# A change to a kernel

A Trainium2 kernel in Tile for eight cores. Each change is traced through the code before it is run; then its result is given, and at the end why.

## The inputs

From the reference program:

~~~python
D_MODEL = 2048
BATCH = 1
SEQ = 512
DEPTH = 1
CTX_LEN = 256
GRID_W = 64
D_MIX = D_MODEL
W_CONV = D_MIX // 2
W_LRU = D_MIX - W_CONV
N_CONV_GROUPS = 16
N_LRU_HEADS = 16
LRU_HEAD_DIM = W_LRU // N_LRU_HEADS
CONV_A_WIDTH = 3
CONV_A_LEFT = 1
CONV_B_WIDTH = 4
CONV_B_LEFT = 2
LRU_C = 8.0
N_DIR = 2
D_IN_PROJ = 4 * W_CONV + 2 * W_LRU
EPS = 1e-6
kernel_name = "hybrid_conv_rglru_parallel_heads_dit"
_drawn_inputs = setup_float32
def setup_float32(seed: int = 0) -> dict:
    key = jax.random.key(0)
    ks = jax.random.split(key, 20)
    f = jnp.float32
    nrm = lambda k, s, sc: jax.random.normal(k, s, f) * sc
    a0 = jax.random.uniform(ks[17], (DEPTH, N_DIR, W_LRU), f, 0.9, 0.999)
    s = a0 ** (1.0 / LRU_C)
    lru_lambda = jnp.log(s) - jnp.log1p(-s)
    return {
        "x": nrm(ks[0], (BATCH, SEQ, D_MODEL), 1.0),
        "c": nrm(ks[1], (BATCH, D_MODEL), 1.0),
        "ctx": nrm(ks[2], (BATCH, CTX_LEN, D_MODEL), 1.0),
        "c_ctx": nrm(ks[3], (D_MODEL,), 1.0),
        "norm_g": 1.0 + nrm(ks[4], (DEPTH, D_MODEL), 0.02),
        "w_ada": nrm(ks[5], (DEPTH, D_MODEL, 3 * D_MODEL), 0.5 * D_MODEL ** -0.5),
        "b_ada": nrm(ks[6], (DEPTH, 3 * D_MODEL), 0.02),
        "w_in": nrm(ks[7], (DEPTH, D_MODEL, D_IN_PROJ), D_MODEL ** -0.5),
        "w_conv_a": nrm(ks[8], (DEPTH, CONV_A_WIDTH, W_CONV), CONV_A_WIDTH ** -0.5),
        "w_conv_b": nrm(ks[9], (DEPTH, CONV_B_WIDTH, W_LRU), CONV_B_WIDTH ** -0.5),
        "b_conv_b": nrm(ks[10], (DEPTH, W_LRU), 0.02),
        "lru_wa": nrm(ks[11], (DEPTH, N_DIR, N_LRU_HEADS, LRU_HEAD_DIM, LRU_HEAD_DIM), LRU_HEAD_DIM ** -0.5),
        "lru_ba": nrm(ks[12], (DEPTH, N_DIR, W_LRU), 0.02),
        "lru_wx": nrm(ks[13], (DEPTH, N_DIR, N_LRU_HEADS, LRU_HEAD_DIM, LRU_HEAD_DIM), LRU_HEAD_DIM ** -0.5),
        "lru_bx": nrm(ks[14], (DEPTH, N_DIR, W_LRU), 0.02),
        "lru_lambda": lru_lambda,
        "w_out": nrm(ks[15], (DEPTH, D_MIX, D_MODEL), D_MIX ** -0.5),
        "final_g": 1.0 + nrm(ks[16], (D_MODEL,), 0.02),
    }
def setup_float32(seed=0):
    import zlib
    import numpy as np
    out = dict(_drawn_inputs(seed))
    spreads = {}
    factors = {'norm_g': 5.216,
     'lru_ba': 200.0,
     'lru_bx': 200.0,
     'final_g': 22.976,
     'ctx': 48.584,
     'c_ctx': 64.0,
     'b_conv_b': 64.0,
     'lru_lambda': 24.328,
     'w_conv_b': 7.345,
     'lru_wa': 8.0,
     'lru_wx': 8.0}
    for name, (base, spread) in spreads.items():
        noise = np.random.default_rng([zlib.crc32(name.encode()), seed]).standard_normal(out[name].shape)
        drawn = base * np.exp(spread * noise) if base else spread * noise
        out[name] = __import__('jax').numpy.asarray(drawn.astype(out[name].dtype))
    for name, factor in factors.items():
        out[name] = (out[name] * factor).astype(out[name].dtype)
    return out
def setup_inputs():
    return {k: jnp.asarray(v).astype(jnp.bfloat16) for k, v in setup_float32(0).items()}
~~~

## The kernel

This version passes the check below. Lines that stand in the diff are not repeated here, as marked.

~~~python
import concourse.bass as bass
from concourse import mybir
from concourse.libnrt import CoreAddress, get_dma_mask_from_physical, logical_to_physical_core_id
from concourse.masks import make_identity
from concourse.replica_groups import get_cc_xor_peer_info
BF = mybir.dt.bfloat16
F32 = mybir.dt.float32
ACT = mybir.ActivationFunctionType
ALU = mybir.AluOpType
ALL = ("core_a", "core_b", "hbm")
COLS = ("hbm", "core_a", "core_b")
GROUPS = [list(range(8))]
EPS = 1e-6
POOL = [mybir.EngineType.Pool]
def input_shard_spec():
    return {
        "x": (None, None, "hbm"),
        "ctx": (None, None, "hbm"),
        "norm_g": (None, COLS),
        "w_in": (None, "hbm", None),
        "w_conv_a": (None, None, ALL),
        "w_conv_b": (None, None, ALL),
        "b_conv_b": (None, ALL),
        "lru_wa": (None, None, ALL, None, None),
        "lru_wx": (None, None, ALL, None, None),
        "lru_ba": (None, None, ALL),
        "lru_bx": (None, None, ALL),
        "lru_lambda": (None, None, ALL),
        "w_out": (None, None, COLS),
        "final_g": (COLS,),
    }
def physical(arm, rank):
    return logical_to_physical_core_id(arm.logical - arm.logical % 8 + rank, arm.node_id_4)
def kernel(tc, ins, outs):
    nc = tc.nc
    out = outs[0]
    with (
        tc.sbuf_pool(name="sb", bufs=1) as sb,
        tc.psum_pool(name="ps", bufs=1) as ps,
        tc.manual_schedule(),
    ):
        V, A, G, T = nc.vector, nc.scalar, nc.gpsimd, nc.tensor
        dma = nc.sync.dma_start
        def after(inst, other):
            tc.add_manual_dep(
                inst.ins, other.ins.name, mybir.DependencyInfo(mybir.DependencyClass.Sync, mybir.DependencyReason.DATA), reason="pace the loads"
            )
            return inst
        xt = [sb.tile([128, 1024], BF, name=f"xt{i}") for i in range(6)]
        crow = sb.tile([128, 2, 16], BF, name="crow")
        def xload(i):
            src = ins["x"][0, 128 * i : 128 * i + 128, :] if i < 4 else ins["ctx"][0, 128 * i - 512 : 128 * i - 384, :]
            return dma(out=xt[i][:], in_=src)
        wssf = sb.tile([128, 16, 2, 129], F32, name="wss")
        wss = wssf[:].bitcast(BF)
        rfinf = wssf[:].rearrange("p k s c -> p (k s) c")
        rfin = rfinf.bitcast(BF)
        rss = sb.tile([128, 6], F32, name="rss")
        allS = sb.tile([128, 8, 4], F32, name="allS")
# ... lines 60 to 77 stand in the diff
        pidT = T.partition_id()
        own = (pidT % 2) * 128
        oth = 128 - own
        colT = (pidT // 2) * 256
        pidV = V.partition_id()
        halfV = pidV % 2
        colV = halfV * 8 + (pidV // 2) * 2
        with tc.collective(
            replica_groups=GROUPS,
# ... lines 87 to 92 stand in the diff
                    cc.remote_dma(dst, src, remote_sem=cc.sems[sem], pid=peer.peer_pid, routing_id=peer.peer_routing_id, dma_engine_mask=peer.peer_dma_mask)
                cc.wait_inc(cc.sems[sem], 16, acquire=[dst])
            def allgather(dst, src, sem):
                inc = cc.remote_dma_broadcast_einops(dst, src, remote_sem=cc.sems[sem], repeat="R p f -> S p R f")
                cc.wait_inc(cc.sems[sem], inc, acquire=[dst])
            ident = sb.tile([128, 128], BF, name="ident")
# ... lines 99 to 170 stand in the diff
            dma(out=prow2[4:6, :], in_=ins["lru_lambda"][0])
# ... lines 172 to 445 stand in the diff
            sqo = sb.tile([128, 256], BF, name="sqo")
            po = [ps.tile([128, 256], F32, name=f"po{i}", tag="A", bufs=4) for i in range(4)]
            def out_b(i):
                T.matmul(po[i][:], ident[:], xt[i][:, bass.ds(colT, 256)], start=True, stop=False)
                for r in range(8):
                    T.matmul(po[i][:], yall[1][:, r, 128 * i : 128 * i + 128], wout[:, 8 + r, :], start=False, stop=False)
            def out_a(i):
                for r in range(8):
                    T.matmul(po[i][:], yall[0][:, r, 128 * i : 128 * i + 128], wout[:, r, :], start=False, stop=(r == 7))
            tot = sb.tile([128, 4], F32, name="tot")
            fin = [sb.tile([128, 8, 256], BF, name=f"fin{i}", tag=f"win{(4, 5, 3, 1)[i]}") for i in range(4)]
            def ship(i):
                A.activation(sqo[:], po[i][:], ACT.Square, accum_out=osbf[:, i, 128:129])
                V.tensor_mul(osb[:, i, 0:256], po[i][:], fgb[:])
                for arm in tc.SwitchCoreId(POOL, n=128):
                    me = arm.logical % 8
                    dst = physical(arm, 0)
                    addr = CoreAddress.from_physical(dst)
                    slot = (me % 2) * 4 + me // 2
                    cc.remote_dma(
                        rfinf[:, 8 * i + slot, :],
                        osbf[:, i, :],
                        remote_sem=cc.sems[15 + i],
                        pid=addr.pnc,
                        routing_id=addr.rid,
                        dma_engine_mask=get_dma_mask_from_physical(physical(arm, me), dst),
                    )
                    if me == 0:
                        total = sum(bin(get_dma_mask_from_physical(physical(arm, r), dst)).count("1") for r in range(8))
                        cc.wait_inc(cc.sems[15 + i], total, acquire=[rfinf[:, 8 * i : 8 * i + 8, :]])
            def finish(i, between=None):
                V.tensor_reduce(
                    tot[:, i : i + 1], rfinf[:, 8 * i : 8 * i + 8, 128:129].rearrange("p a b -> p (a b)"), axis=mybir.AxisListType.X, op=ALU.add
                )
                A.activation(tot[:, i : i + 1], tot[:, i : i + 1], ACT.Sqrt, scale=1.0 / 2048, bias=eps[:])
                if between is not None:
                    ship(between)
                V.reciprocal(tot[:, i : i + 1], tot[:, i : i + 1])
                for e in range(2):
                    V.tensor_scalar_mul(fin[i][:, 4 * e : 4 * e + 4, :], rfin[:, 8 * i + 4 * e : 8 * i + 4 * e + 4, 0:256], tot[:, i : i + 1])
                    dma(out=out[0, 128 * i : 128 * i + 128, 1024 * e : 1024 * e + 1024], in_=fin[i][:, 4 * e : 4 * e + 4, :].rearrange("p a b -> p (a b)"))
            out_b(0)
            out_b(1)
            out_a(0)
            ship(0)
            out_a(1)
            ship(1)
            out_b(2)
            out_a(2)
            finish(0, 2)
            out_b(3)
            out_a(3)
            finish(1, 3)
            finish(2)
            finish(3)
~~~

## The check

Each version is built for the chip and then run in the instruction-level simulator with its race detector on. The run must end, and the outputs must be finite and agree with the reference within bounds. A version can fail by a data race, a semaphore race, a deadlock, NaN or inf, wrong values, a read of memory that it has not written, or a refusal by the build. The simulator fills memory that was never written with NaN and refuses most reads of bytes that still belong to an earlier tile. Tile gives a tile its slot at its first write; tiles of one tag take their slots in the order in which the code first writes them, while other ready work may be reordered; a deadlock over slots is found when the kernel is built.

## Change 1, to the kernel above

~~~diff
--- before.py
+++ after.py
@@ -60,18 +60,19 @@
         allH = sb.tile([128, 8, 4], F32, name="allH")
         rv_ = {s: sb.tile([128, 512], BF, name=f"rv{s}") for s in range(6)}
         rvc = sb.tile([128, 256], BF, name="rvc")
-        rbias = sb.tile([128, 4], F32, name="rbias")
+        rbias = sb.tile([128, 2], F32, name="rbias")
         yall = [sb.tile([128, 8, 512], BF, name="yall0"), sb.tile([128, 8, 512], BF, name="yall1")]
         G.memset(wssf[:, :, :, 128:129], 0.0)
         xload(0)
-        A.dma_start(out=crow[:, 0, :], in_=ins["c"][0, :].rearrange("(p k) -> p k", k=16))
+        dma(out=crow[:, 0, :], in_=ins["c"][0, :].rearrange("(p k) -> p k", k=16))
         xload(1)
-        A.dma_start(out=crow[:, 1, :], in_=ins["c_ctx"][:].rearrange("(p k) -> p k", k=16))
+        dma(out=crow[:, 1, :], in_=ins["c_ctx"][:].rearrange("(p k) -> p k", k=16))
+        adav = ins["w_ada"][0, :, :].rearrange("(p k) c -> p k c", k=16)
+        def adaload(eng, col, s, h):
+            return eng.dma_start(out=wss[:, 8 * h : 8 * h + 8, s, 0:256], in_=adav[:, 8 * h : 8 * h + 8, bass.ds(col + 2048 * s, 256)])
+        pidA = A.partition_id()
+        colA = (pidA % 2) * 1024 + (pidA // 2) * 256
         prow = sb.tile([50, 128], BF, name="prow")
-        A.dma_start(out=prow[0:2, :], in_=ins["norm_g"][0, :].rearrange("(j p) -> j p", p=128))
-        A.dma_start(out=prow[2:50, :], in_=ins["b_ada"][0, :].rearrange("(j p) -> j p", p=128))
-        xload(2)
-        xload(3)
         pid = nc.sync.partition_id()
         jS = pid // 2
         colS = (pid % 2) * 1024 + jS * 256
@@ -87,6 +88,12 @@
             shared_outs=[t[:] for t in (rss, allS, allH, rvc, rbias, *yall, *rv_.values(), wssf)],
             sems=20,
         ) as cc:
+            adaload(A, colA, 1, 0)
+            adaload(A, colA, 1, 1)
+            xload(2)
+            xload(3)
+            A.dma_start(out=prow[0:2, :], in_=ins["norm_g"][0, :].rearrange("(j p) -> j p", p=128))
+            A.dma_start(out=prow[2:50, :], in_=ins["b_ada"][0, :].rearrange("(j p) -> j p", p=128))
             def pair_send(dst, src, sem):
                 for arm in tc.SwitchCoreId(POOL, n=128):
                     peer = get_cc_xor_peer_info(arm.logical, 1, node_id_4=arm.node_id_4)
@@ -99,72 +106,115 @@
             make_identity(nc, ident[:])
             eps = sb.tile([128, 1], F32, name="eps")
             G.memset(eps[:], EPS)
+            ones = sb.tile([128, 128], BF, name="ones")
+            G.memset(ones[:], 1.0)
             wbd = sb.tile([128, 2, 2, 128], BF, name="wbd")
             G.memset(wbd[:], 0.0)
             vl = sb.tile([128, 8, 67], F32, name="vl")
-            vc = sb.tile([128, 259], F32, name="vc")
+            vc = sb.tile([128, 259], BF, name="vc")
             G.memset(vl[:], 0.0)
             G.memset(vc[:], 0.0)
             onesp = sb.tile([128, 67], F32, name="onesp")
             G.memset(onesp[:], 0.0)
             G.memset(onesp[:, 2:66], 1.0)
-            ones = sb.tile([128, 128], BF, name="ones")
-            G.memset(ones[:], 1.0)
             cu = sb.tile([128, 8, 66], BF, name="cu")
             G.memset(cu[:], 0.0)
             junk = sb.tile([128, 1], F32, name="junk")
-            adav = ins["w_ada"][0, :, :].rearrange("(p k) c -> p k c", k=16)
-            def adaload(s, h):
-                return dma(out=wss[:, 8 * h : 8 * h + 8, s, 0:256], in_=adav[:, 8 * h : 8 * h + 8, bass.ds(colS + 2048 * s, 256)])
-            adaload(1, 0)
-            adaload(1, 1)
+            sqa = sb.tile([128, 1024], BF, name="sqa")
+            sqv = sb.tile([128, 1024], BF, name="sqv")
             ss = sb.tile([128, 6], F32, name="ss")
             rs = sb.tile([128, 6], F32, name="rs")
-            xh = [sb.tile([128, 1024], BF, name=f"xh{i}") for i in range(6)]
+            xh = [sb.tile([128, 1024], BF, name=f"xh{i}") for i in range(2)]
             def sumsq(i):
                 if i % 2 == 0:
-                    return A.activation(xh[i][:], xt[i][:], ACT.Square, accum_out=ss[:, i : i + 1])
-                return V.scalar_tensor_tensor(xh[i][:], xt[i][:], 1.0, xt[i][:], op0=ALU.mult, op1=ALU.mult, accum_out=ss[:, i : i + 1])
-            def rstd(lo, hi, on_act, between=None):
-                V.tensor_add(rs[:, lo:hi], ss[:, lo:hi], rss[:, lo:hi])
-                A.activation(rs[:, lo:hi], rs[:, lo:hi], ACT.Sqrt, scale=1.0 / 2048, bias=eps[:])
-                V.reciprocal(rs[:, lo:hi], rs[:, lo:hi])
-                for i in range(lo, hi):
-                    if i in on_act:
-                        A.activation(xh[i][:], xt[i][:], ACT.Identity, scale=rs[:, i : i + 1])
-                    else:
-                        V.tensor_scalar_mul(xh[i][:], xt[i][:], rs[:, i : i + 1])
-                    if i == lo + 1 and between is not None:
-                        between()
-            warm = ps.tile([128, 512], F32, name="warm", tag="A", bufs=4)
+                    return A.activation(sqa[:], xt[i][:], ACT.Square, accum_out=ss[:, i : i + 1])
+                return V.scalar_tensor_tensor(sqv[:], xt[i][:], 1.0, xt[i][:], op0=ALU.mult, op1=ALU.mult, accum_out=ss[:, i : i + 1])
+            def rstd(lo, hi):
+                G.tensor_tensor(rs[:, lo:hi], ss[:, lo:hi], rss[:, lo:hi], op=ALU.add)
+                G.tensor_scalar(rs[:, lo:hi], rs[:, lo:hi], 1.0 / 2048, EPS, op0=ALU.mult, op1=ALU.add)
+                G.tensor_scalar(rs[:, lo:hi], rs[:, lo:hi], -0.5, None, op0=ALU.pow)
+            def bank(name, tag="B"):
+                return ps.tile([128, 512], F32, name=name, tag=tag, bufs=4)
+            warm = bank("warm", "A")
             def spin(n):
                 for _ in range(n):
-                    T.matmul(warm[:], ident[:], xt[1][:, 0:512], start=True, stop=True)
-            spin(2)
-            ppr = ps.tile([128, 50], BF, name="ppr", tag="B", bufs=4)
-            T.transpose(ppr[:], prow[:], ident[0:50, 0:50])
-            spin(9)
+                    T.matmul(warm[:], ident[:], xt[0][:, 0:512], start=True, stop=True)
             th = sb.tile([128, 2, 16], F32, name="th")
             sc2 = sb.tile([128, 16, 2], BF, name="sc2")
             ch = sb.tile([128, 2, 16], F32, name="ch")
             A.activation(junk[:], eps[:], ACT.Tanh)
             sumsq(0)
             A.activation(th[:], crow[:], ACT.Tanh, scale=0.5)
+            V.tensor_scalar(ch[:], crow[:], 0.5, None, op0=ALU.mult)
             sumsq(1)
-            V.tensor_scalar(ch[:], crow[:], 0.5, None, op0=ALU.mult)
             for v in range(2):
                 V.scalar_tensor_tensor(sc2[:, :, v], th[:, v, :], 1.0, ch[:, v, :], op0=ALU.add, op1=ALU.mult)
-            sumsq(2)
-            sq = sumsq(3)
-            A.activation(junk[:], eps[:], ACT.Sqrt)
-            pair_send(rss[:, 0:4], ss[:, 0:4], 0)
             win = [sb.tile([128, 8, 256], BF, name=f"win{s}", tag=f"win{s}") for s in range(6)]
             wv = ins["w_in"][0, :, :].rearrange("(k p) c -> p k c", p=128)
-            def winload(s):
-                return dma(out=win[s][:], in_=wv[:, :, bass.ds(jS * 256 + 1024 * s, 256)])
-            after(xload(4), sq)
+            def winload(s, k0=0, k1=8):
+                return dma(out=win[s][:, k0:k1, :], in_=wv[:, k0:k1, bass.ds(jS * 256 + 1024 * s, 256)])
+            tpk = [ps.tile([128, 2, 512], BF, name=f"tpk{m}", tag="A", bufs=4) for m in range(4)]
+            def xtrans(i):
+                for k in range(8):
+                    T.transpose(tpk[k // 2][:, k % 2, 128 * i : 128 * i + 128], xt[i][:, 128 * k : 128 * k + 128], ident[:])
+            ms = sb.tile([128, 2, 2], F32, name="ms")
+            msh = sb.tile([128, 2, 2], F32, name="msh")
+            def ada(s, pa):
+                for j in range(2):
+                    for k in range(16):
+                        last = T.matmul(pa[j][:], wss[:, k, s, 128 * j : 128 * j + 128], sc2[:, k, :], start=(k == 0), stop=(k == 15))
+                return last
+            ppr = ps.tile([128, 50], BF, name="ppr", tag="B", bufs=4)
+            pa = [ps.tile([128, 2], F32, name=f"pas{j}", tag="B", bufs=4) for j in range(2)]
+            spin(14)
+            xtrans(0)
+            xtrans(1)
+            T.transpose(ppr[:], prow[:], ident[0:50, 0:50])
+            lastpa = ada(1, pa)
+            prm = sb.tile([128, 2], F32, name="prm")
+            bad = sb.tile([128, 3, 2], F32, name="bad")
+            b1 = sb.tile([128, 2], F32, name="b1")
+            V.tensor_copy(prm[:], ppr[:, 0:2])
+            V.tensor_copy(bad[:], ppr[:, 2:50].rearrange("p (s q) -> p s q", s=3)[:, :, bass.ds(colV, 2)])
+            V.tensor_scalar_add(b1[:], bad[:, 1, :], 1.0)
+            for j in range(2):
+                V.tensor_scalar(ms[:, j, :], pa[j][:], b1[:, j : j + 1], prm[:, j : j + 1], op0=ALU.add, op1=ALU.mult)
+            allgather(allS[:], ms[:].rearrange("p a b -> p (a b)"), 10)
+            after(winload(4, 0, 4), lastpa)
+            winload(4, 4, 8)
+            xtrans(2)
+            xtrans(3)
+            sumsq(2)
+            sown = sb.tile([128, 4, 4], F32, name="sown")
+            shown = sb.tile([128, 4, 4], F32, name="shown")
+            half = lambda t: t[:].rearrange("p (j h) f -> p j h f", h=2)[:, :, bass.ds(halfV, 1), :].rearrange("p j h f -> p j (h f)")
+            V.tensor_copy(sown[:], half(allS))
+            sq3 = sumsq(3)
+            pair_send(rss[:, 0:4], ss[:, 0:4], 0)
+            scl = lambda t, k, v: t[:, k // 2, (k % 2) * 2 + v : (k % 2) * 2 + v + 1]
+            hT = sb.tile([128, 8, 512], BF, name="hT")
+            hT2 = sb.tile([128, 8, 512], BF, name="hT2")
+            hTc = sb.tile([128, 8, 256], BF, name="hTc")
+            for k in range(8):
+                if k % 4 < 2:
+                    V.tensor_scalar_mul(hT[:, k, :], tpk[k // 2][:, k % 2, :], scl(sown, k, 0))
+                else:
+                    A.activation(hT[:, k, :], tpk[k // 2][:, k % 2, :], ACT.Identity, scale=scl(sown, k, 0))
+            def pmm(p, s, off, x, lo, n, last=True, ks=(0, 1, 2, 3, 4, 5, 6, 7)):
+                for k in ks:
+                    T.matmul(p[:, 0:n], win[s][:, k, bass.ds(off, 128)], x[:, k, lo : lo + n], start=(k == ks[0]), stop=(k == ks[-1] and last))
+            def fold(p, src, n=512):
+                T.matmul(p[:, 0:n], ident[:], src, start=False, stop=True)
+            def proj(s, off, x=None, last=True, **kw):
+                p = bank(f"p{s}")
+                pmm(p, s, off, hT2 if x is None else x, 0, 512, last, **kw)
+                return p
+            sn = {s: sb.tile([128, 512], BF, name=f"sn{s}") for s in range(6)}
+            snc = sb.tile([128, 256], BF, name="snc")
+            r8 = lambda ap: ap.rearrange("p (a b) -> p a b", a=8)
+            after(winload(5), sq3)
+            xload(4)
             xload(5)
-            winload(4)
             prow2 = sb.tile([14, 128], BF, name="prow2")
             dma(out=prow2[0:2, :], in_=ins["lru_ba"][0])
             dma(out=prow2[2:4, :], in_=ins["lru_bx"][0])
@@ -172,274 +222,235 @@
             dma(out=prow2[6:9, :], in_=ins["w_conv_a"][0])
             dma(out=prow2[9:13, :], in_=ins["w_conv_b"][0])
             dma(out=prow2[13:14, :], in_=ins["b_conv_b"][:, :])
-            prm = sb.tile([128, 2], F32, name="prm")
-            bad = sb.tile([128, 3, 2], F32, name="bad")
-            b1 = sb.tile([128, 2], F32, name="b1")
-            V.tensor_copy(prm[:], ppr[:, 0:2])
-            V.tensor_copy(bad[:], ppr[:, 2:50].rearrange("p (s q) -> p s q", s=3)[:, :, bass.ds(colV, 2)])
-            V.tensor_scalar_add(b1[:], bad[:, 1, :], 1.0)
-            ms = sb.tile([128, 2, 2], F32, name="ms")
-            msh = sb.tile([128, 2, 2], F32, name="msh")
-            def ada(s, pa):
-                for j in range(2):
-                    for k in range(16):
-                        T.matmul(pa[:, j, :], wss[:, k, s, 128 * j : 128 * j + 128], sc2[:, k, :], start=(k == 0), stop=(k == 15))
-            pa = ps.tile([128, 2, 2], F32, name="pas", tag="B", bufs=4)
-            ada(1, pa)
-            spin(3)
-            def send_scale():
-                nonlocal lastmod
-                for j in range(2):
-                    lastmod = V.tensor_scalar(ms[:, j, :], pa[:, j, :], b1[:, j : j + 1], prm[:, j : j + 1], op0=ALU.add, op1=ALU.mult)
-                allgather(allS[:], ms[:].rearrange("p a b -> p (a b)"), 10)
-            lastmod = None
-            rstd(0, 4, (3,), send_scale)
-            after(winload(5), lastmod)
-            adaload(0, 0)
-            tpk = [ps.tile([128, 2, 512], BF, name=f"tpk{m}", tag="A", bufs=4) for m in range(4)]
+            early = (2, 3, 0, 1, 6, 7, 4, 5)
+            pvp = proj(4, oth, hT, ks=early)
+            ev4 = A.activation(sn[4][:], pvp[:], ACT.Identity)
+            rstd(0, 4)
+            dR = sb.tile([128, 4, 128], BF, name="dR")
             for i in range(4):
-                for k in range(8):
-                    T.transpose(tpk[k // 2][:, k % 2, 128 * i : 128 * i + 128], xh[i][:, 128 * k : 128 * k + 128], ident[:])
-            sown = sb.tile([128, 4, 4], F32, name="sown")
-            shown = sb.tile([128, 4, 4], F32, name="shown")
-            half = lambda t: t[:].rearrange("p (j h) f -> p j h f", h=2)[:, :, bass.ds(halfV, 1), :].rearrange("p j h f -> p j (h f)")
-            V.tensor_copy(sown[:], half(allS))
-            scl = lambda t, k, v: t[:, k // 2, (k % 2) * 2 + v : (k % 2) * 2 + v + 1]
-            hT = sb.tile([128, 8, 768], BF, name="hT")
-            for k in range(8):
-                if k % 4 < 2:
-                    V.tensor_scalar_mul(hT[:, k, 0:512], tpk[k // 2][:, k % 2, :], scl(sown, k, 0))
-                else:
-                    A.activation(hT[:, k, 0:512], tpk[k // 2][:, k % 2, :], ACT.Identity, scale=scl(sown, k, 0))
-            def pmm(p, s, off, lo, n, ks=range(8), last=True):
-                for k in ks:
-                    T.matmul(p[:, 0:n], win[s][:, k, bass.ds(off, 128)], hT[:, k, lo : lo + n], start=(k == 0), stop=(k == 7 and last))
-            def bank(name, tag="B"):
-                return ps.tile([128, 512], F32, name=name, tag=tag, bufs=4)
-            def proj(s, off, lo=0, n=512):
-                p = bank(f"p{s}")
-                pmm(p, s, off, lo, n)
-                return p
-            def pmm2(p, s, off, lo, n, last=True):
-                for k in range(8):
-                    T.matmul(p[:, 0:n], win[s][:, k, bass.ds(off, 128)], hT2[:, k, lo : lo + n], start=(k == 0), stop=(k == 7 and last))
-            def proj2(s, off):
-                p = bank(f"p{s}")
-                pmm2(p, s, off, 0, 512)
-                return p
-            sn = {s: sb.tile([128, 512], BF, name=f"sn{s}") for s in range(6)}
-            snc = sb.tile([128, 256], BF, name="snc")
-            def partner(s, sem):
-                p = proj2(s, oth)
-                ev = A.activation(sn[s][:], p[:], ACT.Identity)
-                pair_send(rv_[s][:], sn[s][:], sem)
-                return ev
-            pvp = proj(4, oth)
-            sq5 = sumsq(5)
-            sumsq(4)
-            pair_send(rss[:, 4:6], ss[:, 4:6], 1)
-            after(adaload(0, 1), sq5)
+                G.tensor_scalar(dR[:, i, :], ident[:], rs[:, i : i + 1], None, op0=ALU.mult)
+            pair_send(rv_[4][:], sn[4][:], 2)
+            after(adaload(nc.sync, colS, 0, 0), ev4)
+            adaload(nc.sync, colS, 0, 1)
             for h in range(2):
                 for w, nm in enumerate(("lru_wa", "lru_wx")):
                     dma(out=wbd[64 * h : 64 * h + 64, :, w, 64 * h : 64 * h + 64], in_=ins[nm][0, :, h].rearrange("d i j -> i d j"))
-            A.activation(sn[4][:], pvp[:], ACT.Identity)
-            pair_send(rv_[4][:], sn[4][:], 2)
-            ppr2 = ps.tile([128, 24], BF, name="ppr2", tag="A", bufs=4)
-            T.transpose(ppr2[:, 0:14], prow2[0:14, :], ident[0:14, 0:14])
+            winload(3)
+            pvo = proj(4, own, hT, last=False)
+            pR = bank("pR", "A")
+            T.matmul(pR[:], ones[:], dR[:].rearrange("p a b -> p (a b)"), start=True, stop=True)
+            Rb = sb.tile([128, 512], BF, name="Rb")
+            A.activation(Rb[:], pR[:], ACT.Identity)
+            sumsq(4)
+            for k in range(4):
+                V.tensor_mul(hT2[:, k, :], hT[:, k, :], Rb[:])
+            for k in range(4, 8):
+                G.tensor_mul(hT2[:, k, :], hT[:, k, :], Rb[:])
+            pqp = proj(5, oth, hT)
+            fold(pvo, rv_[4][:])
+            ppr2 = ps.tile([128, 14], BF, name="ppr2", tag="A", bufs=4)
+            T.transpose(ppr2[:], prow2[:], ident[0:14, 0:14])
             prq = sb.tile([128, 14], F32, name="prq")
-            V.tensor_copy(prq[:], ppr2[:, 0:14])
-            hb = sb.tile([128, 4], F32, name="hb")
-            wah = sb.tile([128, 3], F32, name="wah")
-            V.tensor_scalar_mul(hb[:], prq[:, 0:4], 0.5)
-            V.tensor_scalar_mul(wah[:], prq[:, 6:9], 0.5)
-            wb = lambda j: prq[:, 9 + j : 10 + j]
-            wt = sb.tile([128, 64], F32, name="wt")
-            wtc = sb.tile([128, 256], F32, name="wtc")
-            V.tensor_scalar_mul(wt[:], onesp[:, 0:64], wb(0))
-            for j in range(1, 4):
-                V.scalar_tensor_tensor(wt[:], onesp[:, j : j + 64], wb(j), wt[:], op0=ALU.mult, op1=ALU.add)
-            V.tensor_copy(wtc[:], wt[:, 32:33].broadcast_to([128, 256]))
-            V.tensor_copy(wtc[:, 0:32], wt[:, 0:32])
-            V.tensor_copy(wtc[:, 224:256], wt[:, 32:64])
-            pvo = proj(4, own)
-            rstd(4, 6, ())
+            V.tensor_copy(prq[:], ppr2[:])
             sp = sb.tile([128, 2], F32, name="sp")
             A.activation(sp[:], prq[:, 4:6], ACT.Softplus, scale=-1.0)
             A.activation(junk[:], sp[:, 0:1], ACT.Tanh)
+            sumsq(5)
+            pair_send(rss[:, 4:6], ss[:, 4:6], 1)
+            A.activation(sn[5][:], pqp[:], ACT.Identity)
+            pair_send(rv_[5][:], sn[5][:], 3)
+            pqo = proj(5, own, hT)
+            pah = [ps.tile([128, 2], F32, name=f"pah{j}", tag="A", bufs=4) for j in range(2)]
+            ada(0, pah)
+            hb = sb.tile([128, 4], F32, name="hb")
+            wb = lambda j: prq[:, 9 + j : 10 + j]
+            acl = sb.tile([128, 8, 64], F32, name="acl")
+            def tap(j):
+                V.scalar_tensor_tensor(acl[:], vl[:, :, j : j + 64], wb(j), acl[:], op0=ALU.mult, op1=ALU.add)
+            V.tensor_tensor(vl[:, :, 2:66], r8(pvo[:]), r8(Rb[:]), op=ALU.mult)
+            V.tensor_scalar_mul(hb[:], prq[:, 0:4], 0.5)
+            V.tensor_scalar(acl[:], vl[:, :, 0:64], wb(0), prq[:, 13:14], op0=ALU.mult, op1=ALU.add)
+            for j in range(2):
+                lastmod = V.tensor_scalar(msh[:, j, :], pah[j][:], bad[:, 0, j : j + 1], None, op0=ALU.add)
+            allgather(allH[:], msh[:].rearrange("p a b -> p (a b)"), 11)
+            after(winload(1), lastmod)
+            rstd(4, 6)
+            tap(1)
+            for i in range(2):
+                V.tensor_scalar_mul(xh[i][:], xt[4 + i][:], rs[:, 4 + i : 5 + i])
+            V.tensor_copy(shown[:], half(allH))
+            shb = sb.tile([128, 8], BF, name="shb")
+            V.tensor_copy(shb[:].rearrange("p (a b) -> p a b", a=4), shown[:, :, 0::2])
+            pbias = ps.tile([128, 2, 2], F32, name="pbias", tag="A", bufs=4)
+            for m in range(2):
+                for g, s in ((0, 4), (1, 5)):
+                    for k in range(8):
+                        T.matmul(pbias[:, m, g : g + 1], win[s][:, k, 128 * m : 128 * m + 128], shb[:, k : k + 1], start=(k == 0), stop=(k == 7))
+            bsb = sb.tile([128, 2, 2], F32, name="bsb")
+            def shift(k):
+                if k in (4, 5):
+                    A.activation(hT2[:, k, :], hT2[:, k, :], ACT.Identity, bias=scl(shown, k, 0))
+                else:
+                    (G if k == 7 else V).tensor_scalar(hT2[:, k, :], hT2[:, k, :], scl(shown, k, 0), None, op0=ALU.add)
+            for k in (4, 5, 0, 1):
+                shift(k)
+            V.tensor_copy(bsb[:, 1, :], pbias[:, bass.ds(1 - halfV, 1), :].rearrange("p a b -> p (a b)"))
+            bcp = V.tensor_copy(bsb[:, 0, :], pbias[:, bass.ds(halfV, 1), :].rearrange("p a b -> p (a b)"))
+            pair_send(rbias[:], bsb[:, 1, :], 4)
+            for k in (7, 2, 3, 6):
+                shift(k)
+            wgt = sb.tile([128, 16, 256], BF, name="wgt")
+            after(dma(out=wgt[:], in_=adav[:, :, bass.ds(colS + 4096, 256)]), bcp)
+            tpc = [ps.tile([128, 4, 256], BF, name=f"tpc{m}", tag="A", bufs=4) for m in range(2)]
+            for i in range(2):
+                for k in range(8):
+                    T.transpose(tpc[k // 4][:, k % 4, 128 * i : 128 * i + 128], xh[i][:, 128 * k : 128 * k + 128], ident[:])
+            tap(2)
+            pgp = proj(3, oth, ks=(0, 4, 1, 2, 5, 3, 6, 7))
+            for k in range(4):
+                V.tensor_scalar(hTc[:, k, :], tpc[0][:, k, :], scl(sown, k, 1), scl(shown, k, 1), op0=ALU.mult, op1=ALU.add)
+                A.activation(hTc[:, 4 + k, :], tpc[1][:, k, :], ACT.Identity, scale=scl(sown, 4 + k, 1), bias=scl(shown, 4 + k, 1))
+            tap(3)
+            evg = A.activation(sn[3][:], pgp[:], ACT.Identity)
+            pair_send(rv_[3][:], sn[3][:], 6)
+            pcx = bank("pcx", "A")
+            pmm(pcx, 4, oth, hTc, 0, 256)
+            A.activation(snc[:], pcx[:, 0:256], ACT.Identity)
+            pair_send(rvc[:], snc[:], 5)
+            pcv = bank("pcv", "A")
+            pmm(pcv, 4, own, hTc, 0, 256)
+            wt = sb.tile([128, 64], F32, name="wt")
+            dgb = sb.tile([128, 4, 128], BF, name="dgb")
+            dga = sb.tile([128, 3, 128], BF, name="dga")
+            wah = sb.tile([128, 3], F32, name="wah")
+            G.tensor_scalar(wt[:], onesp[:, 0:64], wb(0), None, op0=ALU.mult)
+            for j in range(1, 4):
+                G.scalar_tensor_tensor(wt[:], onesp[:, j : j + 64], wb(j), wt[:], op0=ALU.mult, op1=ALU.add)
+            for j in range(4):
+                G.tensor_scalar(dgb[:, j, :], ident[:], wb(j), None, op0=ALU.mult)
+            G.tensor_scalar(wah[:], prq[:, 6:9], 0.5, None, op0=ALU.mult)
+            for j in range(3):
+                G.tensor_scalar(dga[:, j, :], ident[:], wah[:, j : j + 1], None, op0=ALU.mult)
             m4 = sb.tile([128, 2], F32, name="m4")
             p2 = sb.tile([128, 2], F32, name="p2")
             V.tensor_scalar_mul(m4[:], sp[:], -4.0)
             V.tensor_scalar_mul(p2[:], sp[:], 2.0)
-            pqp = proj(5, oth)
-            A.activation(sn[5][:], pqp[:], ACT.Identity)
-            pair_send(rv_[5][:], sn[5][:], 3)
-            tpc = [ps.tile([128, 4, 256], BF, name=f"tpc{m}", tag="A", bufs=4) for m in range(2)]
-            for i in range(2):
-                for k in range(8):
-                    T.transpose(tpc[k // 4][:, k % 4, 128 * i : 128 * i + 128], xh[4 + i][:, 128 * k : 128 * k + 128], ident[:])
-            pah = ps.tile([128, 2, 2], F32, name="pah", tag="A", bufs=4)
-            ada(0, pah)
-            r8 = lambda ap: ap.rearrange("p (a b) -> p a b", a=8)
-            acl = sb.tile([128, 8, 64], F32, name="acl")
-            def tap(j):
-                V.scalar_tensor_tensor(acl[:], vl[:, :, j : j + 64], wb(j), acl[:], op0=ALU.mult, op1=ALU.add)
-            V.tensor_add(vl[:, :, 2:66], r8(pvo[:]), r8(rv_[4][:]))
-            for k in range(4):
-                V.tensor_scalar_mul(hT[:, k, 512:768], tpc[0][:, k, :], scl(sown, k, 1))
-                A.activation(hT[:, 4 + k, 512:768], tpc[1][:, k, :], ACT.Identity, scale=scl(sown, 4 + k, 1))
-            for j in range(2):
-                lastmod = V.tensor_scalar(msh[:, j, :], pah[:, j, :], bad[:, 0, j : j + 1], None, op0=ALU.add)
-            allgather(allH[:], msh[:].rearrange("p a b -> p (a b)"), 11)
-            after(winload(3), lastmod)
-            pcx = proj(4, oth, 512, 256)
-            A.activation(snc[:], pcx[:, 0:256], ACT.Identity)
-            pair_send(rvc[:], snc[:], 5)
-            pco = proj(4, own, 512, 256)
-            V.tensor_scalar(acl[:], vl[:, :, 0:64], wb(0), prq[:, 13:14], op0=ALU.mult, op1=ALU.add)
-            tap(1)
-            V.tensor_copy(shown[:], half(allH))
-            shb = sb.tile([128, 8, 2], BF, name="shb")
-            V.tensor_copy(shb[:].rearrange("p a v -> p (a v)"), shown[:].rearrange("p a b -> p (a b)"))
-            tap(2)
-            tap(3)
-            pbias = ps.tile([128, 2, 4], F32, name="pbias", tag="A", bufs=4)
-            for m in range(2):
-                for g, s in ((0, 4), (1, 5)):
-                    for k in range(8):
-                        T.matmul(pbias[:, m, 2 * g : 2 * g + 2], win[s][:, k, 128 * m : 128 * m + 128], shb[:, k, :], start=(k == 0), stop=(k == 7))
-            bsb = sb.tile([128, 2, 4], F32, name="bsb")
-            V.tensor_copy(bsb[:, 1, :], pbias[:, bass.ds(1 - halfV, 1), :].rearrange("p a b -> p (a b)"))
-            bcp = V.tensor_copy(bsb[:, 0, :], pbias[:, bass.ds(halfV, 1), :].rearrange("p a b -> p (a b)"))
-            pair_send(rbias[:], bsb[:, 1, :], 4)
-            hT2 = sb.tile([128, 8, 512], BF, name="hT2")
-            for k in (5, 6, 7):
-                G.tensor_scalar(hT2[:, k, :], hT[:, k, 0:512], scl(shown, k, 0), None, op0=ALU.add)
-            for k in (2, 3, 4):
-                A.activation(hT2[:, k, :], hT[:, k, 0:512], ACT.Identity, bias=scl(shown, k, 0))
-            pqo = proj(5, own)
-            acc = sb.tile([128, 256], F32, name="acc")
-            V.tensor_add(vc[:, 2:258], pco[:, 0:256], rvc[:])
-            for k in (0, 1):
-                V.tensor_scalar(hT2[:, k, :], hT[:, k, 0:512], scl(shown, k, 0), None, op0=ALU.add)
-            V.tensor_scalar(acc[:], vc[:, 0:256], wb(0), prq[:, 13:14], op0=ALU.mult, op1=ALU.add)
-            btot = sb.tile([128, 4], F32, name="btot")
+            btot = sb.tile([128, 2], F32, name="btot")
+            hbq = sb.tile([128, 1], F32, name="hbq")
             xb = sb.tile([128, 1024], BF, name="xb")
             V.tensor_add(btot[:], bsb[:, 0, :], rbias[:])
-            V.scalar_tensor_tensor(acc[:], vc[:, 1:257], wb(1), acc[:], op0=ALU.mult, op1=ALU.add)
             V.scalar_tensor_tensor(
                 r8(xb[:, 256:768]), wt[:].unsqueeze(1).broadcast_to([128, 8, 64]), btot[:, 0:1], acl[:], op0=ALU.mult, op1=ALU.add
             )
-            for j in range(2, 4):
-                V.scalar_tensor_tensor(acc[:], vc[:, j : j + 256], wb(j), acc[:], op0=ALU.mult, op1=ALU.add)
-            V.scalar_tensor_tensor(xb[:, 0:256], wtc[:], btot[:, 1:2], acc[:], op0=ALU.mult, op1=ALU.add)
-            V.tensor_copy(xb[:, 768:1024], xb[:, 0:256])
+            V.tensor_scalar_mul(hbq[:], btot[:, 1:2], 0.5)
             tg = [[sb.tile([128, 768], F32, name=f"tg{d}{w}") for w in range(2)] for d in range(2)]
-            def gates(lat):
-                lo_x, n = (256, 512) if lat else (0, 256)
-                for d in range(2):
-                    for w in range(2):
-                        pg = ps.tile([128, 512], F32, name="pg", tag="A", bufs=4)
-                        T.matmul(pg[:, 0:n], wbd[:, d, w, :], xb[:, lo_x : lo_x + n], start=True, stop=True)
-                        lo = (256 if d == 0 else 0) if lat else (0 if d == 0 else 512)
-                        A.activation(tg[d][w][:, lo : lo + n], pg[:, 0:n], ACT.Tanh, scale=0.5, bias=hb[:, 2 * w + d : 2 * w + d + 1])
-            qf = sb.tile([128, 512], F32, name="qf")
+            qn = sb.tile([128, 512], F32, name="qn")
             tq = sb.tile([128, 512], F32, name="tq")
             qs = sb.tile([128, 512], BF, name="qs")
-            gates(True)
-            gates(False)
-            V.scalar_tensor_tensor(qf[:], pqo[:], btot[:, 2:3], rv_[5][:], op0=ALU.add, op1=ALU.add)
-            pgp = proj2(3, oth)
-            evg = V.tensor_copy(sn[3][:], pgp[:])
-            pair_send(rv_[3][:], sn[3][:], 6)
-            wgt = sb.tile([128, 16, 256], BF, name="wgt")
-            after(winload(1), bcp)
-            dma(out=wgt[:], in_=adav[:, :, bass.ds(colS + 4096, 256)])
-            after(winload(2), evg)
-            wout = sb.tile([128, 16, 256], BF, name="wout")
-            wov = ins["w_out"][0, :, :].rearrange("(q p) c -> p q c", p=128)
-            dma(out=wout[:, 8:16, :], in_=wov[:, 8:16, :])
-            winload(0)
-            dma(out=wout[:, 0:8, :], in_=wov[:, 0:8, :])
-            fgb = sb.tile([128, 256], BF, name="fgb")
-            dma(out=fgb[:], in_=ins["final_g"][:].partition_broadcast(128))
             av = [sb.tile([128, 768], F32, name=f"av{d}") for d in range(2)]
             tau = [sb.tile([128, 768], F32, name=f"tau{d}") for d in range(2)]
             st = [sb.tile([128, 768], BF, name=f"st{d}") for d in range(2)]
             bv = [sb.tile([128, 768], BF, name=f"bv{d}") for d in range(2)]
             ix = [sb.tile([128, 768], BF, name=f"ix{d}") for d in range(2)]
             hv = [sb.tile([128, 768], BF, name=f"hv{d}") for d in range(2)]
+            def gates(lat, d):
+                lo_x, n = (256, 512) if lat else (0, 256)
+                for w in range(2):
+                    pg = bank("pg", "A")
+                    T.matmul(pg[:, 0:n], wbd[:, d, w, :], xb[:, lo_x : lo_x + n], start=True, stop=True)
+                    lo = (256 if d == 0 else 0) if lat else (0 if d == 0 else 512)
+                    A.activation(tg[d][w][:, lo : lo + n], pg[:, 0:n], ACT.Tanh, scale=0.5, bias=hb[:, 2 * w + d : 2 * w + d + 1])
+            V.tensor_add(vc[:, 2:258], pcv[:, 0:256], rvc[:])
+            after(winload(2), evg)
+            gates(True, 0)
+            gates(True, 1)
+            pgo = proj(3, own)
+            pcc = bank("pcc", "A")
+            for j in range(4):
+                T.matmul(pcc[:, 0:256], dgb[:, j, :], vc[:, j : j + 256], start=(j == 0), stop=(j == 3))
+            V.tensor_scalar(xb[:, 0:256], pcc[:, 0:256], prq[:, 13:14], None, op0=ALU.add)
+            V.tensor_copy(xb[:, 768:1024], xb[:, 0:256])
+            V.tensor_add(qn[:], pqo[:], rv_[5][:])
+            V.tensor_mul(qn[:], qn[:], Rb[:])
             pgc = ps.tile([128, 2], F32, name="pgc", tag="A", bufs=4)
             for j in range(2):
                 for k in range(16):
                     T.matmul(pgc[:, j : j + 1], wgt[:, k, 128 * j : 128 * j + 128], sc2[:, k, 0:1], start=(k == 0), stop=(k == 15))
+            gates(False, 0)
+            gates(False, 1)
+            wout = sb.tile([128, 16, 256], BF, name="wout")
+            wov = ins["w_out"][0, :, :].rearrange("(q p) c -> p q c", p=128)
+            dma(out=wout[:, 8:16, :], in_=wov[:, 8:16, :])
+            pcp = proj(1, oth)
             gcol = sb.tile([128, 2], F32, name="gcol")
             dg = sb.tile([128, 2, 128], BF, name="dg")
             gtb = sb.tile([128, 256], BF, name="gtb")
+            gf = sb.tile([128, 512], F32, name="gf")
+            tgg = sb.tile([128, 512], F32, name="tgg")
+            gs = sb.tile([128, 512], F32, name="gs")
+            V.tensor_add(gcol[:], pgc[:], bad[:, 2, :])
+            for j in range(2):
+                V.tensor_scalar_mul(dg[:, j, :], ident[:], gcol[:, j : j + 1])
+            V.tensor_add(gf[:], pgo[:], rv_[3][:])
+            A.activation(tq[:], qn[:], ACT.Tanh, scale=0.5, bias=hbq[:])
+            for d in range(2):
+                V.scalar_tensor_tensor(ix[d][:], tg[d][1][:], 1.0, xb[:, 256 * d : 256 * d + 768], op0=ALU.add, op1=ALU.mult)
+            pgr = ps.tile([128, 256], F32, name="pgr", tag="A", bufs=4)
+            T.matmul(pgr[:], ones[:], dg[:].rearrange("p a b -> p (a b)"), start=True, stop=True)
+            A.activation(sn[1][:], pcp[:], ACT.Identity)
+            pair_send(rv_[1][:], sn[1][:], 7)
             for d in range(2):
                 A.activation(av[d][:], tg[d][0][:], ACT.Exp, scale=m4[:, d : d + 1], bias=m4[:, d : d + 1])
                 A.activation(tau[d][:], tg[d][0][:], ACT.Tanh, scale=p2[:, d : d + 1], bias=p2[:, d : d + 1])
-            A.activation(tq[:], qf[:], ACT.Tanh, scale=0.5)
-            V.tensor_add(gcol[:], pgc[:], bad[:, 2, :])
-            for j in range(2):
-                V.tensor_scalar_mul(dg[:, j, :], ident[:], gcol[:, j : j + 1])
-            for d in range(2):
-                V.scalar_tensor_tensor(ix[d][:], tg[d][1][:], 1.0, xb[:, 256 * d : 256 * d + 768], op0=ALU.add, op1=ALU.mult)
-            pgo = proj2(3, own)
-            pgr = ps.tile([128, 256], F32, name="pgr", tag="A", bufs=4)
-            T.matmul(pgr[:], ones[:], dg[:].rearrange("p a b -> p (a b)"), start=True, stop=True)
-            gf = sb.tile([128, 512], F32, name="gf")
-            tgg = sb.tile([128, 512], F32, name="tgg")
-            gs = sb.tile([128, 512], F32, name="gs")
-            V.tensor_add(gf[:], pgo[:], rv_[3][:])
+            A.activation(gtb[:], pgr[:], ACT.Identity)
             A.activation(tgg[:], gf[:], ACT.Tanh, scale=0.5)
-            A.activation(gtb[:], pgr[:], ACT.Identity)
-            V.scalar_tensor_tensor(qs[:], tq[:], 1.0, qf[:], op0=ALU.add, op1=ALU.mult)
+            G.tensor_scalar(tq[:], tq[:], 1.0, None, op0=ALU.add)
+            pco_ = proj(1, own)
+            winload(0)
+            dma(out=wout[:, 0:8, :], in_=wov[:, 0:8, :])
+            fgb = sb.tile([128, 256], BF, name="fgb")
+            dma(out=fgb[:], in_=ins["final_g"][:].partition_broadcast(128))
+            cs = sb.tile([128, 512], BF, name="cs")
+            V.scalar_tensor_tensor(qs[:], qn[:], btot[:, 1:2], tq[:], op0=ALU.add, op1=ALU.mult)
+            V.tensor_add(cs[:], pco_[:], rv_[1][:])
             V.scalar_tensor_tensor(gs[:], tgg[:], 1.0, gf[:], op0=ALU.add, op1=ALU.mult)
+            pup = proj(2, oth)
+            A.activation(sn[2][:], pup[:], ACT.Identity)
+            pair_send(rv_[2][:], sn[2][:], 8)
             for d in range(2):
                 A.activation(st[d][:], tau[d][:], ACT.Sqrt, scale=0.0625)
-            for q in (*range(8, 16), *range(8)):
-                G.tensor_mul(wout[:, q, :], wout[:, q, :], gtb[:])
-            partner(1, 7)
-            cs = sb.tile([128, 512], BF, name="cs")
-            pco_ = bank("pcc")
-            pmm2(pco_, 1, own, 0, 512, last=False)
-            T.matmul(pco_[:], ident[:], rv_[1][:], start=False, stop=True)
             for d in range(2):
                 V.tensor_mul(ix[d][:], ix[d][:], st[d][:])
                 V.scalar_tensor_tensor(bv[d][:], av[d][:], 1.0, ix[d][:], op0=ALU.add, op1=ALU.mult)
                 o = slice(None) if d == 0 else slice(None, None, -1)
                 V.tensor_tensor_scan(hv[d][:, o], av[d][:, o], bv[d][:, o], 0.0, op0=ALU.mult, op1=ALU.add)
+            pbp = proj(0, oth)
+            A.activation(sn[0][:], pbp[:], ACT.Identity)
+            pair_send(rv_[0][:], sn[0][:], 9)
             yb = sb.tile([128, 512], BF, name="yb")
             V.tensor_add(yb[:], hv[0][:, 256:768], hv[1][:, 0:512])
             V.tensor_mul(yb[:], yb[:], qs[:])
-            partner(0, 9)
-            A.activation(cs[:], pco_[:], ACT.Identity)
-            partner(2, 8)
             allgather(yall[1][:], yb[:], 12)
+            for q in (*range(8, 16), *range(8)):
+                G.tensor_mul(wout[:, q, :], wout[:, q, :], gtb[:])
             hs = lambda t: slice(256 * t, 256 * t + 256)
             r4 = lambda ap: ap.rearrange("p (a b) -> p a b", a=4)
-            za = sb.tile([128, 512], F32, name="za")
-            zb = sb.tile([128, 512], BF, name="zb")
             ya = [sb.tile([128, 256], BF, name=f"ya{t}") for t in range(2)]
-            uf = sb.tile([128, 512], BF, name="uf")
-            puo = [bank(f"puo{t}") for t in range(2)]
-            pbo = [bank(f"pbo{t}") for t in range(2)]
-            for s, pp in ((2, puo), (0, pbo)):
-                for t in range(2):
-                    pmm2(pp[t], s, own, 256 * t, 256, last=False)
-                    T.matmul(pp[t][:, 0:256], ident[:], rv_[s][:, hs(t)], start=False, stop=True)
-                    if s == 2:
-                        A.activation(uf[:, hs(t)], pp[t][:, 0:256], ACT.Identity)
             bg = sb.tile([128, 512], BF, name="bg")
             for t in range(2):
+                puo = bank("puo")
+                pmm(puo, 2, own, hT2, 256 * t, 256, last=False)
+                fold(puo, rv_[2][:, hs(t)], 256)
+                pbo = bank("pbo")
+                pmm(pbo, 0, own, hT2, 256 * t, 256, last=False)
+                fold(pbo, rv_[0][:, hs(t)], 256)
                 ct = cu[:, 4 * t : 4 * t + 4, :]
-                zt = r4(za[:, hs(t)])
-                V.tensor_mul(ct[:, :, 1:65], r4(uf[:, hs(t)]), r4(cs[:, hs(t)]))
-                V.tensor_scalar_mul(zt, ct[:, :, 0:64], wah[:, 0:1])
-                V.scalar_tensor_tensor(zt, ct[:, :, 1:65], wah[:, 1:2], zt, op0=ALU.mult, op1=ALU.add)
-                V.tensor_mul(bg[:, hs(t)], pbo[t][:, 0:256], gs[:, hs(t)])
-                V.scalar_tensor_tensor(r4(zb[:, hs(t)]), ct[:, :, 2:66], wah[:, 2:3], zt, op0=ALU.mult, op1=ALU.add)
-                V.tensor_mul(ya[t][:], bg[:, hs(t)], zb[:, hs(t)])
+                V.tensor_tensor(ct[:, :, 1:65], r4(puo[:, 0:256]), r4(cs[:, hs(t)]), op=ALU.mult)
+                pz = bank("pz")
+                for j in range(3):
+                    T.matmul(r4(pz[:, 0:256]), dga[:, j, :], ct[:, :, j : j + 64], start=(j == 0), stop=(j == 2))
+                V.tensor_mul(bg[:, hs(t)], pbo[:, 0:256], gs[:, hs(t)])
+                V.tensor_mul(ya[t][:], pz[:, 0:256], bg[:, hs(t)])
                 allgather(yall[0][:, :, hs(t)], ya[t][:], 13 + t)
             osbf = sb.tile([128, 4, 129], F32, name="osb")
             osb = osbf[:].bitcast(BF)
~~~

### Trace

1. Hunks in order.
   - Setup: `rbias` shrinks to [128, 2]. The `crow` loads move to SP. `adaload` takes an engine. `colA` is added. `xload(2)`, `xload(3)` and the `prow` loads move inside the collective.
   - Front: `vc` becomes BF. `sqa` and `sqv` are new, and `xh` shrinks to two tiles. `rstd` moves to GpSimd with `pow`. Raw `xt` is transposed into `tpk`. `pa` becomes two tiles. New are `hT2`, `hTc`, `proj` with `ks`, and `fold`.
   - Middle: `dR`, `pR`, `Rb`, `shift`, `dgb`, `dga`, `pcc`, `qn` and `hbq` appear. `acc`, `wtc`, `za`, `zb` and `uf` go. The tags A and B get new sequences.
   - Tail: the last loop uses `puo`, `pbo` and `pz`, and the `wout` scaling moves after `allgather(..., 12)`.

2. Early loads. `adaload(A, colA, 1, 0)` uses the ACT register `pidA` in an ACT-issued DMA, while later calls use `nc.sync` with `colS`. `colA` equals `colS`: (pid%2)*1024 + (pid//2)*256. The DMA writes bf16 columns 0:256 of 258, and the earlier memset writes float column 128, which is bf16 256:257. The bytes are disjoint. Is `prow` ready for `T.transpose(ppr[:], prow[:], ...)`? Both row ranges 0:2 and 2:50 are loaded first on ACT, so all 50 rows are written.

3. Tag A, four banks, in order of first write: `warm`, `tpk0..3`, `pR`, `ppr2`, `pah0`, `pah1`, `pbias`, `tpc0`, `tpc1`, `pcx`, `pcv`, four `pg`, `pcc`, `pgc`, four `pg`, `pgr`, `po0..3`.
   - `tpk3` needs `warm`, whose 14 matmuls precede it on TensorE.
   - `pR` needs `tpk0`, freed by the `hT` loop. That loop needs `allS` and not `pR`.
   - `pbias` needs `pR`, freed by the `Rb` activation. `tpc0` needs `ppr2`, freed by `prq`. `tpc1` and `pcx` need `pah`, freed by the `msh` writes. `pcv` needs `pbias`, freed by the `bsb` copies.
   - The four latent `pg` need `tpc0`, `tpc1`, `pcx`, `pcv`; the last is freed by `V.tensor_add(vc[:, 2:258], ...)`, written before `gates(True, 0)`.
   - Suspicion: the last `pg` of `gates(False, 1)` could want the slot of `pgc`, whose reader `gcol` is written after it. Slots come from a free pool, and the first `pg` of `gates(False, 0)` is freed by its own Tanh before that. Under strict rotation, `gcol` on VectorE follows only `qn` and `xb` work, which does not wait for that gate. No cycle either way.

4. Tag B: `ppr`, `pas0`, `pas1`, `pvp`, `pvo`, `pqp`, `pqo`, `pgp`, `pgo`, `pcp`, `pco_`, `pup`, `pbp`, then `puo`, `pbo`, `pz` twice. `pvo` takes `ppr`'s bank after `bad` is copied. `pgo` takes `pvo`'s after the `vl` multiply, `pco_` takes `pgp`'s after `sn[3]`, and `pbp` takes `pgo`'s after `gf`. The second `puo` reuses `pbp`'s bank, read by `sn[0]`; the second `pz` reuses the first `pbo`'s bank, read by `bg`. Each reader is written earlier.

5. An open group: `pvo = proj(4, own, hT, last=False)` is followed by `pR` and `pqp` matmuls before `fold(pvo, rv_[4][:])`. By the Trainium skill's PSUM page, a `first_mm` clears bits only over its own bank and quadrants. `pR` and `pqp` hold other banks, so `pvo`'s sum survives. With `ks=early`, start falls at k=2 and stop at k=5; all of 0..7 occur once.

6. Cross-engine cycle around the fold? TensorE waits at `pR` for `dR`, which needs `rs`, hence `rss`, hence `pair_send(rss[:, 0:4], ...)`, which needs `ss` 0..3. Those sums need only the `x` loads and, through VectorE order, `sown`. GpSimd then sends `sn[4]`, which ACT wrote before `Rb`. The peer does the same, so `rv_[4]` arrives. ACT then waits for `prq` at `sp`, which needs `ppr2`, after the fold. The chain is acyclic.

7. SP waits: `winload(4, 0, 4)` after `lastpa`, `winload(5)` after `sq3`, `adaload` half 0 after `ev4`, `winload(1)` after `lastmod`, `wgt` after `bcp`, `winload(2)` after `evg`. `ev4` needs `win[4]` only; `lastmod` needs `wss` plane 0, issued earlier; `bcp` needs `win[5]` and `allH`; `evg` needs `win[3]`, issued before `winload(1)`. Every wait points to something whose loads lie ahead of it.

8. Latent algebra. `dR[:, i, :]` is the identity times `rs`, so ones-transpose times `dR` puts rs of token n in every row of column n. `vl` is (own + partner)·R, the unshifted normalised projection; both cores hold the same sums after the exchange. The shift enters `xb` through `wt` and `btot[:, 0:1]`. `shown[:, :, 0::2]` picks v=0 for both k of each j, 8 values for `shb`. `pbias` is [128, m, g], so `btot[:, 1:2]` belongs to s=5, as `hbq` and `qs` use it. `qs` is (qn + b)(tanh + 1), the former form.

9. Other projections use `hT2` after shifting. Indices 4, 5, 0, 1 then 7, 2, 3, 6 cover each k once; the multiply covers 0..3 on VectorE and 4..7 on GpSimd. `pgp` uses all eight k. Is `hT2` read unshifted anywhere? `pqp` and `pqo` pass `hT` explicitly; `proj(3, ...)` comes after the shifts.

10. Context. `xh[i]` holds `xt[4 + i]` times `rs`, transposed into `tpc`. `hTc` applies scale and shift with v=1: VectorE writes k 0..3, ACT 4..7. The padding in `vc` comes from its memset, columns 0, 1 and 258. `pcc` sums four diagonals over `vc[:, j : j + 256]`, max index 258 of 259, and the bias is added into `xb`. This agrees with the old edge-corrected `wtc` form.

11. Tail. `ct` columns 1:65 come from `puo` times `cs`; columns 0 and 65 are zero from the memset. `pz` sums three taps with 4×64 moving columns, 256 fp32 outputs, within one bank. `ya` multiplies `pz` with `bg`: one PSUM input per VectorE instruction, which also holds for `vl`, `qn`, `cs` and `bg`.

12. Engine legality. GpSimd operands (`rs`, `ss`, `dR`, `hT2`, `wt`, `dgb`, `dga`, `tq`) all lie in SBUF. The Trainium skill does not say whether GpSimd takes `pow` or `scalar_tensor_tensor`; this stays an uncertainty rather than a finding. `Rb`, `vc` and one more rounding of `hT2` are bf16, a modest precision loss, in line with other bf16 stages.

13. Semaphores 0, 10, 2, 1, 3, 11, 4, 6, 5, 7, 8, 9, 12, 13, 14 and 15..18 each serve one transfer set, all below 20. `pair_send(rbias[:], bsb[:, 1, :], 4)` matches at two columns. Space shrinks: `xh` loses 8192 bytes a partition, and the removed work tiles offset the new ones.

14. No fault follows from the printed lines. The riskiest new access is the late accumulate into `pvo`, closed by its own bank and the `acquire=[dst]` on `rv_[4]`. The residual risks are a refusal of a GpSimd operation and the added rounding. The forecast is a pass.

Verdict before the run: it passes the check (chance of passing: 75 in 100).

### Result

The version was refused by the build.

~~~text
AssertionError: tensor_scalar on nc.gpsimd: op0=pow and op1=bypass must each be one of bypass, add, subtract, mult, max, min, is_equal, is_gt, is_ge, is_le, is_lt, the Pool engine's TENSOR_SCALAR op set (neuron-cc: NCC_IXCG966 "Instruction engine check failed (Pool)"; a bit-vector op pair is a Vector-engine-only form there, NCC_IBIR766). not_equal and the bit-vector ops run on nc.vector.tensor_scalar; divide, pow, mod and abs_max on neither engine's tensor_scalar
~~~

## Trying a fix

The message refuses a `tensor_scalar` on `nc.gpsimd` with `op0=pow` and `op1=bypass`. The only printed line with that form is the third of `rstd`, `G.tensor_scalar(rs[:, lo:hi], rs[:, lo:hi], -0.5, None, op0=ALU.pow)`, added by the change; its `None` gives the bypass. `rstd(0, 4)` reaches it first, and `rstd(4, 6)` would repeat it. Step 12 left this operation open. The two lines before use add and mult, which the list admits. Moving `pow` to VectorE does not help, since the message excludes it from both engines' `tensor_scalar`. A repair has to supply one over the square root of the mean square plus EPS. The kernel did so before with a `Sqrt` on ScalarE and `V.reciprocal`; only the refused line needs that pair. No other printed `G.tensor_scalar` uses an operation outside the list.

~~~diff
--- before.py
+++ after.py
@@ -133,5 +133,6 @@
                 G.tensor_tensor(rs[:, lo:hi], ss[:, lo:hi], rss[:, lo:hi], op=ALU.add)
                 G.tensor_scalar(rs[:, lo:hi], rs[:, lo:hi], 1.0 / 2048, EPS, op0=ALU.mult, op1=ALU.add)
-                G.tensor_scalar(rs[:, lo:hi], rs[:, lo:hi], -0.5, None, op0=ALU.pow)
+                A.activation(rs[:, lo:hi], rs[:, lo:hi], ACT.Sqrt)
+                V.reciprocal(rs[:, lo:hi], rs[:, lo:hi])
             def bank(name, tag="B"):
                 return ps.tile([128, 512], F32, name=name, tag=tag, bufs=4)
~~~

Both replacement operations are already used in the earlier version, and EPS is still added before the root. ScalarE and VectorE now wait in their queues for `rss`, but both pair sends into it are issued before the matching `rstd` and need nothing after it, so no cycle arises. No tile or semaphore is added. The main risk is a fault that the build had not reached, above all `G.scalar_tensor_tensor` on `wt`, then accuracy of the bf16 stages. Chance of passing: 66 in 100.

The patched version was refused by the build.

~~~text
ValueError: I-1471: Engine Pool is invalid for TensorScalarPtr instruction. Must be DVE. A scalar_tensor_tensor runs only on the Vector engine (DVE), and the compiler refuses the program. Use nc.vector.scalar_tensor_tensor
~~~

### A second try, on top of the first

The first try removed its fault: the message about `pow` is gone, and one that it had hidden shows. The new message, I-1471, says that Pool cannot take a `TensorScalarPtr` instruction, which a `scalar_tensor_tensor` becomes; it must run on DVE, the Vector engine. The only printed one on GpSimd is `G.scalar_tensor_tensor(wt[:], onesp[:, j : j + 64], wb(j), wt[:], ...)`, run for `j` 1 to 3 after the change moved the `wt` sums from VectorE. Step 12 left this operation open too. This repair issues these three on VectorE. The opening product for `wt` moves with them, as in the earlier version, so that VectorE need not wait there behind GpSimd's sends. The diagonals `dgb` and `dga` stay on GpSimd, with mult only.

~~~diff
--- before.py
+++ after.py
@@ -325,7 +325,7 @@
             dga = sb.tile([128, 3, 128], BF, name="dga")
             wah = sb.tile([128, 3], F32, name="wah")
-            G.tensor_scalar(wt[:], onesp[:, 0:64], wb(0), None, op0=ALU.mult)
+            V.tensor_scalar_mul(wt[:], onesp[:, 0:64], wb(0))
             for j in range(1, 4):
-                G.scalar_tensor_tensor(wt[:], onesp[:, j : j + 64], wb(j), wt[:], op0=ALU.mult, op1=ALU.add)
+                V.scalar_tensor_tensor(wt[:], onesp[:, j : j + 64], wb(j), wt[:], op0=ALU.mult, op1=ALU.add)
             for j in range(4):
                 G.tensor_scalar(dgb[:, j, :], ident[:], wb(j), None, op0=ALU.mult)
~~~

Both forms ran on VectorE in the earlier version with the same shapes. Their inputs `onesp` and `prq` are ready long before, and `xb`, the reader of `wt`, follows on VectorE, so no new wait between engines arises. The other `G.` calls printed are memsets, tensor-tensor forms and `tensor_scalar` with add or mult. What remains is a deadlock over PSUM slots when the kernel is built, or a fault that appears only in the simulator: a race, or accuracy of the bf16 stages. Chance of passing: 77 in 100.

The patched version passed the check.

The pass confirms the last patch, on top of the first try's; the patched version was not run on a chip. Together they cure both faults. They give up a small part of the change: the root and reciprocal, and the `wt` sums, leave GpSimd, and `rstd` crosses engines again. The message asked only for the three `scalar_tensor_tensor` to move.

## Why change 1 failed

The build's own text decides the case: on GpSimd both ops of a `tensor_scalar` must come from the Pool engine's set, and `pow` is in no `tensor_scalar`, on either engine. The first refusal hid a second one with its own rule: a `scalar_tensor_tensor` runs only on the Vector engine. Before the change `rstd` formed its root with `ACT.Sqrt` and `V.reciprocal`, and `wt` was summed by `V.scalar_tensor_tensor`, so neither form was issued on GpSimd.

On a chip. The build refuses this version, so no program exists and nothing reaches a chip.

The trace in hindsight. Step 12 went wrong. It named both operations, `pow` and `scalar_tensor_tensor`, and left both as "an uncertainty rather than a finding". The runs show that each was a fault. It checked only that the operands lie in SBUF; neither operation was held against what the engine can execute. The printed hint was that the diff moved both pieces of work off the engines that had done them. Step 14 then forecast a pass with that legality open.

Five smaller statements are also wrong, and none bears on the refusals. Step 1 lists `hT2` as new; the earlier version already had it as a [128, 8, 512] tile, and the change only moves its allocation and fills it differently. Step 2 gives float column 128 as bf16 256:257; it covers columns 256 and 257, the slice 256:258, which is still disjoint from 0:256. Step 7 says that `ev4` "needs `win[4]` only"; `pvp` also reads `hT`, so `ev4` needs the `x` loads and `allS` as well, whose loads are likewise issued earlier. Step 8 says that "both cores hold the same sums after the exchange", which is not true of `vl`: `own` is `(pidT % 2) * 128`, so each core of a pair completes the sums of its own 128 columns. Step 13 says that the removed work tiles offset the new ones; `sqa`, `sqv`, `dR`, `Rb`, `dgb` and `dga` add 7936 bytes a partition, while `acc`, `wtc`, `za`, `zb` and `uf` free 6144, so it is the 8192 bytes of `xh` that make the space shrink.

To carry over. When a change moves arithmetic to GpSimd, check the instruction itself and each `op0` and `op1` of its `tensor_scalar` against what the Pool engine takes, not only that the operands are in SBUF. `pow` is refused in `tensor_scalar` on GpSimd and on VectorE alike, and any `scalar_tensor_tensor` is refused on GpSimd.
